# A change to a kernel

A Trainium2 kernel in raw Bass. Each change is traced through the code before it is run; then its result is given, and at the end why.

## The inputs

From the reference program:

~~~python
D_MODEL = 1024
BATCH = 1
SEQ = 256
DEPTH = 2
DEC_BATCH = 8
DEC_SEQ = 1
PAST_LEN = 256
PAGE_SIZE = 128
N_HEADS = 16
HEAD_DIM = D_MODEL // N_HEADS
MOBA_BLOCK = 256
MOBA_TOPK = 3
QUERY_CHUNK = 64
CONV_WIDTH = 31
D_FF = 2816
N_EXPERTS = 8
MOE_TOPK = 2
D_FF_EXPERT = 3584
EXPERT_GROUP = 128
N_ATTN_LAYERS = (DEPTH + 1) // 2
N_CONV_LAYERS = DEPTH // 2
LN_EPS = 1e-5
DEEPNORM_ALPHA = (2 * DEPTH) ** 0.25
DEEPNORM_BETA = (8 * DEPTH) ** -0.25
kernel_name = 'moba_conformer_moe_decoder_step'
~~~

The reference program's inputs, by name, type and shape:

~~~text
x_prompt: float32 [1, 256, 1024]
x_sample: float32 [8, 1, 1024]
cache_k: float32 [1, 20, 128, 16, 64]
cache_v: float32 [1, 20, 128, 16, 64]
state_conv: float32 [1, 8, 30, 1024]
page_table: int32 [8, 2]
c_prompt: float32 [1, 1024]
c_sample: float32 [8, 1024]
ada_w: float32 [2, 1024, 6144]
ada_b: float32 [2, 6144]
ln_g: float32 [2, 2, 1024]
ln_b: float32 [2, 2, 1024]
attn_w_qkv: float32 [1, 1024, 3072]
attn_w_o: float32 [1, 1024, 1024]
conv_w_pw1: float32 [1, 1024, 2048]
conv_b_pw1: float32 [1, 2048]
conv_w_dw: float32 [1, 31, 1024]
conv_b_dw: float32 [1, 1024]
conv_ln_g: float32 [1, 1024]
conv_ln_b: float32 [1, 1024]
conv_w_pw2: float32 [1, 1024, 1024]
conv_b_pw2: float32 [1, 1024]
ffn_w1: float32 [1, 1024, 2816]
ffn_w3: float32 [1, 1024, 2816]
ffn_w2: float32 [1, 2816, 1024]
moe_w_router: float32 [1, 1024, 8]
moe_b_router: float32 [1, 8]
moe_w1: float32 [1, 8, 1024, 3584]
moe_w3: float32 [1, 8, 1024, 3584]
moe_w2: float32 [1, 8, 3584, 1024]
~~~

## The kernel

This version passes the check below. Parts that the changes do not touch are left out, as marked.

~~~python
from contextlib import ExitStack
import concourse.bass as bass
from concourse import mybir
F32 = mybir.dt.float32
F32R = mybir.dt.float32r
I32 = mybir.dt.int32
U32 = mybir.dt.uint32
ALU = mybir.AluOpType
ACT = mybir.ActivationFunctionType
AX = mybir.AxisListType
P = 128
D = 1024
KC = D // P
TP = 256
NS = 8
T = TP + NS
TILES = ((0, 128), (128, 128), (256, NS))
H, HD = 16, 64
# ... lines 19 to 35 left out
ALPHA = float(4.0 ** 0.25)
EPS = 1e-5
MASKED = -1e30
RING = 7
SLOTW = 2048
UNITS = 2
UW = SLOTW // UNITS
# ... lines 43 to 48 stand in the diff
for _j in range(EJ + 1):
    _kinds = (["w1", "w3"] if _j < EJ else []) + (["w2"] if _j else [])
# ... lines 51 to 55 left out
def build(nc, x_prompt, x_sample, cache_k, cache_v, state_conv, page_table, c_prompt, c_sample,
# ... lines 57 to 61 left out
    with ctx:
        def sb(name, shape, dt=F32, at=ctx):
            return at.enter_context(nc.sbuf_tensor(name, shape, dt))
        sems = {}
        def ev(name):
            if name not in sems:
                sems[name] = ctx.enter_context(nc.semaphore(name))
            return sems[name]
        ring = sb("ring", [P, RING, SLOTW])
        xT = sb("xT", [P, KC, T])
# ... lines 72 to 76 left out
        zT = sb("zT", [P, KC, T])
        prm = sb("prm", [P, 512])
        adaT = sb("adaT", [P, 2, 48, 9])
        ident = sb("ident", [P, P])
        ones = sb("ones", [P, P])
        mean_w = sb("mean_w", [P, P])
        before = sb("before", [P, P])
# ... lines 84 to 90 left out
        rstd = sb("rstd", [P, T])
        t8 = sb("t8", [P, KC, NS])
# ... lines 93 to 101 left out
        banks = ctx.enter_context(nc.psum_tensor("banks", [P, 8, 512], F32))
# ... lines 103 to 105 left out
        def carve(start):
            at = [start]
            def take(n, parts=P):
                a = at[0]
                at[0] += n
                assert at[0] <= arena_end, at[0]
                return arena[0:parts, a:a + n]
# ... lines 113 to 164 left out
        dw_diag = C(DIAGS * P).rearrange("p (i n) -> p i n", i=DIAGS)
        u_p = C(D, CW - 1)
# ... lines 167 to 173 stand in the diff
        moe = ExitStack()
        x_hi2 = sb("x_hi2", [P, KC, 2, P], F32R, at=moe)
        x_lo2 = sb("x_lo2", [P, KC, 2, P], F32R, at=moe)
        g_hi2 = sb("g_hi2", [P, 2, 4, 2 * P], F32R, at=moe)
        g_lo2 = sb("g_lo2", [P, 2, 4, 2 * P], F32R, at=moe)
        x_hi, x_lo = x_hi2[:, :, 0, :], x_lo2[:, :, 0, :]
# ... lines 180 to 183 left out
        h_tok = sb("h_tok", [P, 3, D], at=moe)
# ... lines 185 to 188 left out
        dif = sb("dif", [P, 3], at=moe)
        edif = sb("edif", [P, 3], at=moe)
        gts = sb("gts", [P, 3, 2], at=moe)
        oh = sb("oh", [P, 2, 3, NE], at=moe)
        sel = sb("sel", [P, 3, NE], at=moe)
# ... lines 194 to 200 stand in the diff
        place = sb("place", [P, CANDS], at=moe)
        at_place = sb("at_place", [P, LIST, CANDS], at=moe)
        at_value = g2[:, 512:512 + LIST * CANDS].rearrange("p (l c) -> p l c", l=LIST)
        n_items = sb("n_items", [P, 4], I32, at=moe)
        column_of = sb("column_of", [P, LIST], I32, at=moe)
# ... lines 206 to 290 left out
        psum_filled, psum_drained = ev("psum_filled"), ev("psum_drained")
# ... lines 292 to 308 left out
        class Steps:
# ... lines 310 to 317 left out
            def add(self, sem, by):
                self.settle()
                self.eng.sem_inc(sem, by)
                self.n[id(sem)] = self.n.get(id(sem), 0) + by
            def reach(self, behind):
                self.eng.wait_ge(self.sem, self.n[id(self.sem)] - behind)
            def settle(self):
                for key, sem in self.open.items():
                    self.eng.wait_ge(sem, self.n[key])
                self.open = {}
            def announce(self, name):
                self.settle()
                self.eng.sem_inc(ev(name), 1)
        @block_.tensor
        def _(pe):
            def group(name):
                n = len(order)
                if n >= NBANK:
                    pe.wait_ge(psum_drained, n - NBANK + 1)
                order.append(name)
                where[name] = n
                return banks[:, n % NBANK, :]
            def filled(ins):
                ins.then_inc(psum_filled, 1)
            def slot_done(name):
                used[index[name]] = (psum_filled, len(order))
            def halves(name, k, m):
                i = (split_no[name] * UNITS + k // 4) % SPLITS
                cols = slice((k % 4) * 256 + m * P, (k % 4) * 256 + (m + 1) * P)
# ... lines 347 to 349 left out
            def dense(slots, x_hi, x_lo, behind=None):
                for s in slots:
                    wait_split(s)
                    for m in range(2):
                        bk = group((s, m))
                        for k in range(KC):
                            hi, lo = halves(s, k, m)
# ... lines 357 to 389 left out
            def turn(name, src, parts, n):
                for half in range(2):
                    bk = group((name, half))
                    for i in range(4):
                        mm = pe.transpose(bk[0:parts, i * P:(i + 1) * P], src(half * 4 + i), ident[:, :])
                    filled(mm)
            def mean_chunk(i, z, c):
                pe.wait_ge(ev("ln_chunk_ready"), KC * i + c + 1)
# ... lines 398 to 408 left out
            def norm(i, z, s, rest=(KC - 2, KC - 1), beside=()):
                for c in rest:
# ... lines 411 to 419 stand in the diff
                    ada_rows(*f)
            stat, stat2 = banks[:, 6, :], banks[:, 7, :]
            pe.wait_ge(ev("constants_ready"), 1)
            pe.wait_ge(ev("params_loaded"), 16 * 10)
            bk = group("prm")
# ... lines 425 to 466 left out
            for c in range(KC):
# ... lines 468 to 478 left out
                for hh in range(2):
                    r, cols = slice(hh * HD, (hh + 1) * HD), slice((2 * c + hh) * HD, (2 * c + hh + 1) * HD)
# ... lines 481 to 533 left out
            for cb in range(4):
                two = [group(("f2", cb, m)) for m in range(2)]
                for kb in range(3):
# ... lines 537 to 540 left out
                    for m in range(2):
                        for k in range(min(KC, FM - kb * KC)):
                            hi, lo = halves(name, k, m)
# ... lines 544 to 620 left out
            gT_b = banks[:, 6, :]
            gs_b = banks[:, 7, :]
            xT_b = banks[:, 2:4, :].rearrange("p b n -> p (b n)")
            def gather():
                for k in range(KC):
# ... lines 626 to 641 stand in the diff
                            if u == 0:
                                pe.wait_ge(ev("moe_g_lo_ready"), EJ * w + j + 1)
                            if u == 0 and j == 0:
                                pe.wait_ge(ev("moe_out_kept"), w + 1)
                            a = slice(u * P, (u + 1) * P)
# ... lines 647 to 666 left out
                        for jj in range(EJ):
                            if n == last_unit("w3", jj) + TURN:
                                pe.wait_ge(ev("moe_g_ready"), EJ * w + jj + 1)
                                if jj == 0:
                                    pe.wait_ge(ev("moe_y_added"), KC * w + 1)
# ... lines 672 to 678 left out
                for k in range(KC):
                    if k >= 2:
                        pe.wait_ge(ev("moe_y_added"), KC * w + k)
# ... lines 682 to 684 left out
            def gather_pair(d):
                pe.wait_ge(ev("pair_sel_ready"), d + 1)
                for k in range(KC):
                    bk = banks[:, k // 2, (k % 2) * 256:(k % 2) * 256 + 256]
                    for i, (t0, tn) in enumerate(TILES):
# ... lines 690 to 702 stand in the diff
                            if u == 0:
# ... lines 704 to 739 left out
                for k in range(KC):
                    if k >= 4:
                        pe.wait_ge(ev("pair_y_added"), KC * d + k - 2)
                    bk = banks[:, 4 + k % 4, 0:T]
                    pe.matmul(bk, out_sb[:, k * P:(k + 1) * P], gs_p[:, 0, :], start=True, stop=False)
                    pe.matmul(bk, out_p[:, k * P:(k + 1) * P], gs_p[:, 1, :], start=False, stop=True)\
# ... lines 746 to 754 stand in the diff
                n = where[name]
                act.wait_ge(psum_filled, n + 1)
                return banks[:, n % NBANK, :]
# ... lines 758 to 766 stand in the diff
            def split(name):
# ... lines 768 to 772 left out
                for u in range(UNITS):
                    o, e = u * UW, min((u + 1) * UW, size)
                    act.copy(w_hi[:, (q * UNITS + u) % SPLITS, 0:e - o], ring[:, n % RING, o:e]).then_inc(ev("w_hi_ready"), 1)
# ... lines 776 to 779 left out
            def operand(i):
                for half in range(2):
                    c = slice(4 * half, 4 * half + 4)
                    act.wait_ge(ev("h_part_ready"), 2 * i + half + 1)
                    act.copy(h_hi[:, c, :], hT[:, c, :]).then_inc(ev("h_hi_ready"), 1)
# ... lines 785 to 846 left out
            for m in range(KC):
# ... lines 848 to 851 left out
                act.activation(sgc[:, m % 2, :], bk[:, 0:T], ACT.Sigmoid,
                               bias=prm[:, PRM_PW1 + KC + m:PRM_PW1 + KC + m + 1]).then_inc(ev("sigmoid_ready"), 1)
# ... lines 854 to 861 left out
            for half in range(2):
                act.wait_ge(ev("conv_normed"), half + 1)
                for c in range(4 * half, 4 * half + 4):
                    last = act.activation(hT[:, c, :], ydw[:, c, :], ACT.Silu, scale=prm[:, PRM_CLG + c:PRM_CLG + c + 1],
                                          bias=prm[:, PRM_CLB + c:PRM_CLB + c + 1])
                    last.then_inc(ev("conv_silu_ready"), 1)
                act.wait_ge(ev("conv_silu_ready"), 4 * half + 4)
                act.copy(h_hi[:, 4 * half:4 * half + 4, :], hT[:, 4 * half:4 * half + 4, :]).then_inc(ev("h_hi_ready"), 1)
# ... lines 870 to 882 stand in the diff
            def tail(w):
                act.wait_ge(ev("moe_units_used"), EU * w + SPLITS + EU)
                act.copy(out_sb, out_b).then_inc(ev("moe_out_kept"), 1)
                gathered(w + 2)
            def expert(w, first=False):
                def unit_used(n):
                    act.wait_ge(ev("moe_units_used"), EU * w + SPLITS + n + 1)
                for n in range(EU):
# ... lines 891 to 895 left out
                    act.copy(w_hi[:, n % SPLITS, :], ring[:, pos_of(s), o:o + UW]).then_inc(ev("moe_hi_ready"), 1)
                    if n == SPLITS - 1 and not first:
                        tail(w - 1)
                    if first and n in (20, 28, 36):
                        i = (n - 20) // 8
                        tn = TILES[i][1]
                        act.copy(h_tok_hi[i][0:tn, :], h_tok[0:tn, i, :]).then_inc(ev("h_tok_hi_ready"), 1)
                    for j in range(EJ):
                        if n == last_unit("w1", j) + SPLITS - 1:
                            unit_used(last_unit("w1", j))
                            act.activation(g_tok[:, :], banks[:, 2 * (j % 2), :], ACT.Silu)\
                               .then_inc(ev("moe_silu_ready"), 1)
                        if n == last_unit("w3", j) + TURN + SPLITS - 1:
# ... lines 909 to 917 stand in the diff
                    if n % UNITS == 0:
# ... lines 919 to 921 left out
                    act.copy(w_hi[:, n % SPLITS, :], ring[:, pos_of(s), o:o + UW]).then_inc(ev("moe_hi_ready"), 1)
                    for j in range(EJ):
# ... lines 924 to 929 left out
                        if n == last_unit("w3", j) + SPLITS:
                            act.wait_ge(ev("pair_g_ready"), EJ * d + j + 1)
                            act.copy(g_hi2[:, j % 2, :, :].rearrange("p c n -> p (c n)"), g2[:, :]).then_inc(ev("pair_g_hi_ready"), 1)
                gathered_pair(d + 1)
                act.wait_ge(ev("moe_units_used"), EU * w + SPLITS + EU)
                act.copy(out_sb, out_b).then_inc(ev("pair_out_kept"), 1)
            def between(last):
                tail(last)
# ... lines 938 to 943 stand in the diff
            settle, announce = step.settle, step.announce
            taken = [0]
            def take(name):
                n = taken[0]
                assert order[n] == name, (order[n], name)
                taken[0] += 1
                dve.wait_ge(psum_filled, n + 1)
                return banks[:, n % NBANK, :]
            def drained(ins, by=1):
                step(ins, psum_drained, by)
            def ada_row(layer, j):
                bk = take(("ada", layer, j))
                drained(dve.tensor_copy(arow[(layer * 12 + j) % 4], bk[:, :]))
                announce("ada_row_kept")
                pending.append((layer, j))
            def ada_turn():
# ... lines 960 to 963 left out
                drained(dve.scalar_tensor_tensor(adaT[:, layer, 4 * j:4 * j + 4, :], bk[:, 0:36].rearrange("p (m n) -> p m n", n=9),
# ... lines 965 to 1014 left out
            def norm_modulate(n, z, g, b, i, beside=()):
                rstd_ready(n, z)
                for half in range(2):
# ... lines 1018 to 1026 left out
                    step(dve.tensor_tensor(hT[:, s, TP:T], t8[:, s, :], fuse_b[:, s, 1:9], ALU.add))
                    if i is not None:
                        announce("h_part_ready")
                if i is not None:
                    low_halves(i, 1)
                announce("h_ready")
                for f in beside:
                    ada_row(*f)
                affine(z, g, b, xT)
            def residual_start():
                settle()
                step(dve.tensor_scalar(zT[:, :, :], xT[:, :, :], ALPHA, None, ALU.mult))
                settle()
            def residual_chunk(layer, k, c, src, done):
                step(dve.tensor_tensor(t8[:, c, :], src[:, TP:T], adaT[:, layer, k * KC + c, 1:9], ALU.mult))
                done(dve.scalar_tensor_tensor(zT[:, c, 0:TP], src[:, 0:TP], col(layer, k, c), zT[:, c, 0:TP], ALU.mult, ALU.add))
                settle()
                step(dve.tensor_tensor(zT[:, c, TP:T], zT[:, c, TP:T], t8[:, c, :], ALU.add), ev("ln_chunk_ready"))
            def rstd_ready(i, z):
# ... lines 1046 to 1053 stand in the diff
                settle()
            def affine(z, g, b, out):
                for c in range(KC):
                    step(dve.tensor_scalar(out[:, c, :], z[:, c, :], prm[:, g + c:g + c + 1], prm[:, b + c:b + c + 1],
                                           ALU.mult, ALU.add))
                announce("ln_done")
            def norm(i, z, g, b, out):
                rstd_ready(i, z)
                for c in (slice(0, 4), slice(4, 8)):
                    step(dve.tensor_tensor(z[:, c, :], z[:, c, :], rstd[:, :].unsqueeze(1).to_broadcast([P, 4, T]), ALU.mult))
                    if out is None:
                        announce("conv_normed")
                settle()
                if out is None:
                    announce("ln_done")
                else:
                    affine(z, g, b, out)
            dve.wait_ge(ev("constants_ready"), 1)
            bk = take("prm")
            step(dve.tensor_copy(prm[:, 0:208], bk[:, 0:208]))
            drained(dve.tensor_copy(prm[:, 256:504], bk[:, 256:504]))
# ... lines 1075 to 1101 left out
            for i, (t0, tn) in enumerate(TILES):
                for half in range(2):
                    bk = take((("v_tok", i), half))
                    cols = slice(half * 512, (half + 1) * 512)
                    drained(dve.tensor_copy(v_tok[:, i, cols] if i < 2 else v_s[:, cols], bk[0:tn, :]))
            announce("v_ready")
            for i, (t0, tn) in enumerate(TILES):
                for half in range(2):
                    bk = take((("k_tok", i), half))
                    cols = slice(half * 512, (half + 1) * 512)
# ... lines 1112 to 1259 left out
            def tap(j, c):
                ins = dve.scalar_tensor_tensor(ydw[:, c, 0:TP], up[:, c, j:j + TP], w_dw(j, c), ydw[:, c, 0:TP], ALU.mult, ALU.add)
# ... lines 1262 to 1322 left out
            for c in range(KC):
                bk = take((("p2", c // 2), c % 2))
                drained(dve.tensor_scalar(tmp_c, bk[:, 0:T], prm[:, PRM_PW2 + c:PRM_PW2 + c + 1], None, ALU.add))
# ... lines 1326 to 1335 left out
            def select(n, w):
                dve.wait_ge(moe_step, n)
                for i in range(3):
                    last = dve.tensor_scalar(sel_t[:, i, :], iota_slot[:, :], rank_c[:, i:i + 1], None, ALU.is_equal)
                    if i == 2:
                        last.then_inc(ev("moe_sel_ready"), 1)
# ... lines 1342 to 1349 stand in the diff
            settle()
            bk = take("logits")
            for i, (t0, tn) in enumerate(TILES):
                (drained if i == 2 else step)(dve.tensor_copy(logit[0:tn, i, :], bk[0:tn, 8 * i:8 * i + 8]))
# ... lines 1354 to 1369 left out
            dve.wait_ge(ev("gate_exps_ready"), 1)
# ... lines 1371 to 1381 left out
                                              ALU.mult, ALU.add))
# ... lines 1383 to 1392 stand in the diff
                                              ALU.add, ALU.mult))
# ... lines 1394 to 1401 left out
            drained(dve.tensor_scalar(listed[:, ITEMS + 1:], counts[:, 1:NE], float(P), None, ALU.is_gt))
            settle()
            for i, (t0, tn) in enumerate(TILES):
                step(dve.tensor_scalar(rank_w[0:tn, i, 0:NE], rank_w[0:tn, i, 0:NE], -1.0, None, ALU.add))
            settle()
            dve.tensor_copy(rank_c[:, :], rank_w[:, :, 0]).then_inc(moe_step, 1)
            select(1, 0)
            step(dve.tensor_copy(scan[:, 0, CANDS:], listed[:, :]))
            settle()
            a = 0
            while 1 << a < CANDS:
# ... lines 1413 to 1439 left out
                step(dve.tensor_scalar(rank_w[:, :, g * NE:(g + 1) * NE], rank_w[:, :, 0:NE], float(-P * g), None, ALU.add))
# ... lines 1441 to 1448 stand in the diff
                gathered(w + 2)
                for k in range(KC):
                    dve.wait_ge(ev("moe_y_filled"), KC * w + k + 1)
                    if k == 0:
                        dve.wait_ge(ev("moe_y_added"), KC * w + 1)
                    dve.tensor_tensor(zT[:, k, :], zT[:, k, :], banks[:, 6 + k % 2, 0:T], ALU.add)\
                       .then_inc(ev("moe_y_added"), 1)
            def expert(w, first=False):
                for n in range(EU):
                    s, o = n // UNITS, (n % UNITS) * UW
                    dve.wait_ge(ev("moe_hi_ready"), EU * w + n + 1)
                    dve.tensor_tensor(w_lo[:, n % SPLITS, :], ring[:, pos_of(s), o:o + UW],
                                      w_hi[:, n % SPLITS, :].bitcast(F32), ALU.subtract).then_inc(ev("moe_lo_ready"), 1)
# ... lines 1462 to 1498 left out
            def select_pair(d, w):
# ... lines 1500 to 1510 left out
                for g in range(2):
                    for i in range(3):
                        last = dve.tensor_scalar(gsel_p[:, g, i, :], iota_slot[:, :], rank_p[:, g, i:i + 1], gate_p[:, i:i + 1],
# ... lines 1514 to 1523 stand in the diff
                    dve.wait_ge(ev("moe_hi_ready"), EU * w + n + 1)
                    dve.tensor_tensor(w_lo[:, n % SPLITS, :], ring[:, pos_of(s), o:o + UW],
                                      w_hi[:, n % SPLITS, :].bitcast(F32), ALU.subtract).then_inc(ev("moe_lo_ready"), 1)
                    if n == 4 + SPLITS + 1:
                        dve.wait_ge(ev("pair_gs_filled"), d + 1)
                        dve.tensor_copy(gs_p[:, :, :], banks[:, 4:6, 0:T]).then_inc(ev("pair_gs_kept"), 1)
                    if n == 30:
                        select_pair(d + 1, w + 1)
                    for j in range(EJ):
# ... lines 1533 to 1537 left out
                        if n == last_unit("w3", j) + SPLITS:
                            dve.wait_ge(ev("pair_g_hi_ready"), EJ * d + j + 1)
                            g_j = g_hi2[:, j % 2, :, :].rearrange("p c n -> p (c n)")
                            dve.tensor_tensor(g_lo2[:, j % 2, :, :].rearrange("p c n -> p (c n)"), g2[:, :], g_j.bitcast(F32),
                                              ALU.subtract).then_inc(ev("pair_g_lo_ready"), 1)
                gathered_pair(d + 1)
                dve.wait_ge(ev("moe_units_used"), EU * w + SPLITS + EU)
                dve.tensor_copy(out_p[:, :], banks[:, 6:8, :].rearrange("p b n -> p (b n)")).then_inc(ev("pair_out_kept"), 1)
                for k in range(KC):
                    dve.wait_ge(ev("pair_y_filled"), KC * d + k + 1)
                    dve.tensor_tensor(zT[:, k, :], zT[:, k, :], banks[:, 4 + k % 4, 0:T], ALU.add).then_inc(ev("pair_y_added"), 1)
            dve.sem_inc(ev("moe_gsel_parts"), 2)
            def between(last):
                tail(last)
                dve.sem_inc(ev("pair_y_added"), 1)
                select_pair(0, last + 1)
# ... lines 1554 to 1573 stand in the diff
            sp.dma_start(c_rows[1:9, :], c_sample).then_inc(ev("c_loaded"), 16)
            sp.dma_start(pages_sb[:, :], page_table.rearrange("(o n) g -> o (n g)", o=1)).then_inc(ev("pages_loaded"), 16)
            for dst, src in (
# ... lines 1577 to 1586 left out
                sp.dma_start(dst, src).then_inc(ev("params_loaded"), 16)
            sp.dma_start(kx_tok, x_prompt[0].rearrange("(i p) d -> p i d", p=P)).then_inc(ev("x_loaded"), 16)
            sp.dma_start(kx_s[0:NS, :], x_sample[:, 0, :]).then_inc(ev("x_loaded"), 16)
            sp.dma_start(wr[:, :, :], moe_w_router[0].rearrange("(k p) e -> p k e", p=P)).then_inc(ev("router_loaded"), 16)
            sp.dma_start(br[:, :], moe_b_router).then_inc(ev("router_loaded"), 16)
            def ring_free(n):
                if n >= RING:
                    name, _loads, who = stream[n - RING]
                    if who == "dve":
                        sp.wait_ge(ev("key_slots_used"), name[1] + 1)
# ... lines 1597 to 1601 left out
            for n, (_name, loads, _who) in enumerate(stream):
                ring_free(n)
                for at, width, kn, src, page in loads:
                    if page is None:
                        dst = ring[:, n % RING, at:at + width].rearrange("p (k n) -> p k n", k=kn)
                    else:
# ... lines 1608 to 1613 left out
                        dst = ring[:, n % RING, at:at + width]
                        src = src[bass.ds(phys, 1)].rearrange("o s h d -> (o s) (h d)")
                    sp.dma_start(dst, src).then_inc(slot_sem[n % RING], 16)
            def expert_load(e, s):
                kind, j, part = EXPERT_SLOTS[s]
# ... lines 1619 to 1623 left out
                dst = ring[:, pos_of(s), :].rearrange("p (k n) -> p k n", n=src.shape[-1])
                sp.dma_start(dst, src).then_inc(slot_sem[pos_of(s)], 16)
            def expert(e, w, s):
                sp.wait_ge(ev("moe_lo_ready"), EU * w + UNITS * (s - RING + 1))
# ... lines 1628 to 1634 left out
            sp.wait_ge(ev("moe_list_ready"), 1)
            items = sp.value_load(n_items[0:1, 0:1], min_val=NE, max_val=MAX_ITEMS)
            with sp.Fori(1, MAX_ITEMS) as w:
                with sp.If(items > w):
                    e = sp.value_load(expert_of[0:1, bass.ds(w, 1)], min_val=0, max_val=NE - 1)
# ... lines 1640 to 1650 stand in the diff
            def do(ins):
                step(ins)
                step.settle()
            do(pool.memset(ident[:, :], 0.0))
            do(pool.affine_select(out=ident[:, :], in_=ident[:, :], compare_op=ALU.not_equal, fill=1.0,
# ... lines 1656 to 1682 left out
            for m, pattern, mult in ((e8, [[-H, NS]], 1), (e8T, [[1, P]], -H)):
                do(pool.memset(m, 1.0))
                do(pool.affine_select(out=m, in_=m, compare_op=ALU.is_ge, fill=0.0, base=0, pattern=pattern,
                                      channel_multiplier=mult))
                do(pool.affine_select(out=m, in_=m, compare_op=ALU.is_ge, fill=0.0, base=H - 1,
# ... lines 1688 to 1695 stand in the diff
            pool.wait_ge(ev("v_ready"), 1)
            store(nv_prompt[0, 0].rearrange("(i p) h d -> p i (h d)", p=P), v_tok)
# ... lines 1698 to 1701 left out
            pool.wait_ge(ev("ln_done"), 2)
            for i in range(2):
                pool.dma_start(st_rows[0:120, i, :], state_conv[0].rearrange("n j d -> (n j) d")[120 * i:120 * (i + 1), :])\
                    .then_inc(ev("state_loaded"), 16)
# ... lines 1706 to 1711 stand in the diff
_INS = ['x_prompt', 'x_sample', 'cache_k', 'cache_v', 'state_conv', 'page_table', 'c_prompt', 'c_sample',
        'ada_w', 'ada_b', 'ln_g', 'ln_b', 'attn_w_qkv', 'attn_w_o', 'conv_w_pw1', 'conv_b_pw1', 'conv_w_dw',
# ... lines 1714 to 1736 left out
~~~

## The check

Each version is built for the chip and then run in the instruction-level simulator with its race detector on. The run must end, and the outputs must be finite and agree with the reference within bounds. A version can fail by a data race, a semaphore race, a deadlock, NaN or inf, wrong values, a read of memory that it has not written, or a refusal by the build. The simulator fills memory that was never written with NaN and refuses most reads of bytes that still belong to an earlier tile.

## Change 1, to the kernel above

~~~diff
--- before.py
+++ after.py
@@ -43,6 +43,7 @@
 SPLITS = 4
 AHEAD = SPLITS // UNITS
 TURN = 2
+PARTS = 4
 NBANK = 6
 PRM_LNG, PRM_LNB, PRM_PW1, PRM_BDW, PRM_CLG, PRM_CLB, PRM_PW2, PRM_DW = 96, 128, 160, 176, 184, 192, 200, 256
 EXPERT_SLOTS = []
@@ -167,7 +168,7 @@
         u_s = C(D, NS)
         pre.close()
         ffn = ExitStack()
-        _below = sb("_below_g", [P, KC * T], at=ffn)
+        sb("norm_and_gate_rows", [P, KC * T], at=ffn)
         g_hi_f = sb("g_hi_f", [P, FM, T], F32R, at=ffn)
         g_lo_f = sb("g_lo_f", [P, FM, T], F32R, at=ffn)
         ffn.close()
@@ -194,7 +195,6 @@
         rank_w = sb("rank_w", [P, 3, ITEMS + 1], at=moe)
         gate_w = sb("gate_w", [P, 3, ITEMS + 1], at=moe)
         rank_c = sb("rank_c", [P, 3], at=moe)
-        rank_n = sb("rank_n", [P, 3], at=moe)
         gate_c = sb("gate_c", [P, 3], at=moe)
         listed = sb("listed", [P, CANDS], at=moe)
         scan = sb("scan", [P, 2, 2 * CANDS], at=moe)
@@ -411,9 +411,9 @@
                     mean_chunk(i, z, c)
                 for f in beside[:1]:
                     ada_rows(*f)
-                for half in range(2):
-                    pe.wait_ge(ev("ln_squares_ready"), 2 * i + half + 1)
-                    for c in range(4 * half, 4 * half + 4):
+                for part in range(PARTS):
+                    pe.wait_ge(ev("ln_squares_ready"), PARTS * i + part + 1)
+                    for c in range(KC)[part * KC // PARTS:(part + 1) * KC // PARTS]:
                         mm = pe.matmul(stat2[:, 0:T], mean_w[:, :], s[:, c, :], start=(c == 0), stop=(c == KC - 1))
                 mm.then_inc(ev("stats_filled"), 1)
                 for f in beside[1:]:
@@ -626,16 +626,18 @@
                     for i, (t0, tn) in enumerate(TILES):
                         mm = pe.matmul(xT_b[:, k * P:(k + 1) * P], h_tok[0:tn, i, k * P:(k + 1) * P], sel_t[0:tn, i, :],
                                        start=(i == 0), stop=(i == 2))
-                mm.then_inc(ev("moe_x_filled"), 1)
+                    if k % 4 == 3:
+                        mm.then_inc(ev("moe_x_filled"), 1)
             pe.wait_ge(psum_drained, len(order))
             pe.sem_inc(ev("moe_units_used"), SPLITS)
             pe.wait_ge(ev("moe_sel_ready"), 1)
             gather()
             def expert(w, first=False):
-                pe.wait_ge(ev("moe_x_lo_ready"), w + 1)
                 for s, (kind, j, part) in enumerate(EXPERT_SLOTS):
                     for u in range(2 * part, 2 * part + UNITS):
                         n = s * UNITS + u % UNITS
+                        if n in (0, 2):
+                            pe.wait_ge(ev("moe_x_lo_ready"), 2 * w + 1 + n // 2)
                         pe.wait_ge(ev("moe_lo_ready"), EU * w + n + 1)
                         hi, lo = w_hi[:, n % SPLITS, :], w_lo[:, n % SPLITS, :]
                         if kind == "w2":
@@ -690,13 +692,15 @@
                         for j, h in enumerate((h_tok_hi[i], h_tok_lo[i])):
                             mm = pe.matmul(bk, h[0:tn, k * P:(k + 1) * P], sel_p[0:tn, i, :, :].rearrange("p g n -> p (g n)"),
                                            start=(i == 0 and j == 0), stop=(i == 2 and j == 1))
-                mm.then_inc(ev("pair_x_filled"), 1)
+                    if k % 4 == 3:
+                        mm.then_inc(ev("pair_x_filled"), 1)
             def pair(d, w):
-                pe.wait_ge(ev("pair_x_lo_ready"), d + 1)
                 out_p_b = [out_b, banks[:, 6:8, :].rearrange("p b n -> p (b n)")]
                 for s, (kind, j, part) in enumerate(EXPERT_SLOTS):
                     for u in range(2 * part, 2 * part + UNITS):
                         n = s * UNITS + u % UNITS
+                        if n in (0, 2):
+                            pe.wait_ge(ev("pair_x_lo_ready"), 2 * d + 1 + n // 2)
                         pe.wait_ge(ev("moe_lo_ready"), EU * w + n + 1)
                         hi, lo = w_hi[:, n % SPLITS, :], w_lo[:, n % SPLITS, :]
                         if kind == "w2":
@@ -746,9 +750,13 @@
                       .then_inc(ev("pair_y_filled"), 1)
             passes(pe, expert, pair, lambda last: gather_pair(0))
             norm(4, zT, hT, range(KC))
-            pe.wait_ge(ev("y_ready"), 1)
-            for i, (t0, tn) in enumerate(TILES):
-                turn(("y", i), lambda c: xT[:, c, t0:t0 + tn], tn, 2)
+            for half in range(2):
+                pe.wait_ge(ev("y_ready"), half + 1)
+                for i, (t0, tn) in enumerate(TILES):
+                    bk = group(("y", half, i))
+                    for c in range(4):
+                        mm = pe.transpose(bk[0:tn, c * P:(c + 1) * P], xT[:, 4 * half + c, t0:t0 + tn], ident[:, :])
+                    filled(mm)
         @block_.scalar
         def _(act):
             def see(name):
@@ -758,9 +766,9 @@
             def free(name):
                 act.wait_ge(psum_drained, where[name] + 1)
             def norm(i, z, s):
-                for half in range(2):
-                    c = slice(4 * half, 4 * half + 4)
-                    act.wait_ge(ev("ln_centered"), 2 * i + half + 1)
+                for part in range(PARTS):
+                    c = slice(part * KC // PARTS, (part + 1) * KC // PARTS)
+                    act.wait_ge(ev("ln_centered"), PARTS * i + part + 1)
                     act.activation(s[:, c, :], z[:, c, :], ACT.Square).then_inc(ev("ln_squares_ready"), 1)
                 act.wait_ge(ev("stats_filled"), 2 * i + 2)
                 act.activation(std[:, :], banks[:, 7, 0:T], ACT.Sqrt, bias=eps_t[:, 0:1]).then_inc(ev("ln_std_ready"), 1)
@@ -870,13 +878,20 @@
             for j in range(4):
                 split_behind(("p2", j))
             norm(3, zT[:, :, :], sq)
-            act.wait_ge(ev("top_ready"), 1)
-            act.activation(edif[:, :], dif[:, :], ACT.Exp).then_inc(ev("gate_exps_ready"), 1)
+            for i, (t0, tn) in enumerate(TILES):
+                for half in range(2):
+                    bk = see((("h_tok", i), half))
+                    act.copy(h_tok[0:tn, i, half * 512:(half + 1) * 512], bk[0:tn, :]).then_inc(ev("h_tok_kept"), 1)
+                if i == 0:
+                    act.wait_ge(ev("top_ready"), 1)
+                    act.activation(edif[:, :], dif[:, :], ACT.Exp).then_inc(ev("gate_exps_ready"), 1)
             out_b = banks[:, 4:6, :].rearrange("p b n -> p (b n)")
             xT_b = banks[:, 2:4, :].rearrange("p b (k n) -> p (b k) n", n=P)
             def gathered(n):
-                act.wait_ge(ev("moe_x_filled"), n)
-                act.copy(x_hi, xT_b).then_inc(ev("moe_x_hi_ready"), 1)
+                for half in range(2):
+                    c = slice(4 * half, 4 * half + 4)
+                    act.wait_ge(ev("moe_x_filled"), 2 * n - 1 + half)
+                    act.copy(x_hi[:, c, :], xT_b[:, c, :]).then_inc(ev("moe_x_hi_ready"), 1)
             act.wait_ge(ev("u_stored"), 32)
             act.sem_inc(ev("moe_out_kept"), 1)
             gathered(1)
@@ -909,9 +924,10 @@
                             act.wait_ge(ev("moe_gT_filled"), EJ * w + j + 1)
                             act.copy(g_hi[:, j % 2, :], banks[:, 6, :]).then_inc(ev("moe_g_hi_ready"), 1)
             def gathered_pair(d):
-                act.wait_ge(ev("pair_x_filled"), d + 1)
-                act.copy(x_hi2[:, :, :, :].rearrange("p k g n -> p (k g n)"), banks[:, 0:4, :].rearrange("p b n -> p (b n)"))\
-                   .then_inc(ev("pair_x_hi_ready"), 1)
+                for half in range(2):
+                    act.wait_ge(ev("pair_x_filled"), 2 * d + half + 1)
+                    act.copy(x_hi2[:, 4 * half:4 * half + 4, :, :].rearrange("p k g n -> p (k g n)"),
+                             banks[:, 2 * half:2 * half + 2, :].rearrange("p b n -> p (b n)")).then_inc(ev("pair_x_hi_ready"), 1)
             def pair(d, w):
                 for n in range(EU):
                     s = n // UNITS
@@ -938,6 +954,9 @@
                 gathered_pair(0)
             passes(act, expert, pair, between)
             norm(4, zT[:, :, :], hT[:, :, :])
+            for half in range(2):
+                for i, (t0, tn) in enumerate(TILES):
+                    act.copy(h_tok[0:tn, i, half * 512:(half + 1) * 512], see(("y", half, i))[0:tn, :]).then_inc(ev("y_tok_ready"), 1)
         @block_.vector
         def _(dve):
             step = Steps(dve, ev("vector_step"))
@@ -1046,8 +1065,9 @@
                 settle()
                 dve.wait_ge(ev("stats_filled"), 2 * i + 1)
                 mean = banks[:, 6, 0:T]
-                for c in (slice(0, 4), slice(4, 8)):
-                    step(dve.tensor_tensor(z[:, c, :], z[:, c, :], mean.unsqueeze(1).to_broadcast([P, 4, T]), ALU.subtract),
+                for part in range(PARTS):
+                    c = slice(part * KC // PARTS, (part + 1) * KC // PARTS)
+                    step(dve.tensor_tensor(z[:, c, :], z[:, c, :], mean.unsqueeze(1).to_broadcast([P, KC // PARTS, T]), ALU.subtract),
                          ev("ln_centered"))
                 dve.wait_ge(ev("ln_std_ready"), i + 1)
                 step(dve.reciprocal(rstd[:, :], std[:, :]))
@@ -1342,8 +1362,6 @@
                     else:
                         last.then_inc(ev("moe_sel_parts"), 1)
             dve.wait_ge(ev("u_stored"), 32)
-            step(dve.tensor_scalar(xT[:, :, :], xT[:, :, :], ALPHA, None, ALU.mult))
-            step(dve.memset(zT[:, :, :], 0.0), ev("moe_y_added"))
             step(dve.memset(logit[:, :, :], 0.0))
             step(dve.memset(rank_w[:, :, :], -1.0))
             step(dve.memset(gate_w[:, :, :], 0.0))
@@ -1383,10 +1401,12 @@
             settle()
             for g in range(1, GROUPS):
                 step(dve.tensor_copy(gate_w[:, :, g * NE:(g + 1) * NE], gate_w[:, :, 0:NE]))
-            for i, (t0, tn) in enumerate(TILES):
+            step(dve.tensor_scalar(xT[:, :, :], xT[:, :, :], ALPHA, None, ALU.mult))
+            for i in range(3):
                 for half in range(2):
-                    bk = take((("h_tok", i), half))
-                    drained(dve.tensor_copy(h_tok[0:tn, i, half * 512:(half + 1) * 512], bk[0:tn, :]))
+                    take((("h_tok", i), half))
+                    dve.wait_ge(ev("h_tok_kept"), 2 * i + half + 1)
+                    step.add(psum_drained, 1)
             bk = take("ranks")
             for i, (t0, tn) in enumerate(TILES):
                 step(dve.scalar_tensor_tensor(rank_w[0:tn, i, 0:NE], bk[0:tn, 8 * i:8 * i + 8], 1.0, sel[0:tn, i, :],
@@ -1441,8 +1461,11 @@
             announce("moe_list_ready")
             xT_b = banks[:, 2:4, :].rearrange("p b (k n) -> p (b k) n", n=P)
             def gathered(n):
-                dve.wait_ge(ev("moe_x_hi_ready"), n)
-                dve.tensor_tensor(x_lo, xT_b, x_hi.bitcast(F32), ALU.subtract).then_inc(ev("moe_x_lo_ready"), 1)
+                for half in range(2):
+                    c = slice(4 * half, 4 * half + 4)
+                    dve.wait_ge(ev("moe_x_hi_ready"), 2 * n - 1 + half)
+                    dve.tensor_tensor(x_lo[:, c, :], xT_b[:, c, :], x_hi[:, c, :].bitcast(F32), ALU.subtract)\
+                       .then_inc(ev("moe_x_lo_ready"), 1)
             dve.sem_inc(ev("moe_gsel_ready"), 1)
             gathered(1)
             def tail(w):
@@ -1514,10 +1537,11 @@
                                                  ALU.is_equal, ALU.mult)
                 last.then_inc(ev("pair_gsel_ready"), 1)
             def gathered_pair(d):
-                dve.wait_ge(ev("pair_x_hi_ready"), d + 1)
-                x = x_hi2[:, :, :, :].rearrange("p k g n -> p (k g n)")
-                dve.tensor_tensor(x_lo2[:, :, :, :].rearrange("p k g n -> p (k g n)"), banks[:, 0:4, :].rearrange("p b n -> p (b n)"),
-                                  x.bitcast(F32), ALU.subtract).then_inc(ev("pair_x_lo_ready"), 1)
+                for half in range(2):
+                    dve.wait_ge(ev("pair_x_hi_ready"), 2 * d + half + 1)
+                    hi, lo = (x[:, 4 * half:4 * half + 4, :, :].rearrange("p k g n -> p (k g n)") for x in (x_hi2, x_lo2))
+                    dve.tensor_tensor(lo, banks[:, 2 * half:2 * half + 2, :].rearrange("p b n -> p (b n)"), hi.bitcast(F32),
+                                      ALU.subtract).then_inc(ev("pair_x_lo_ready"), 1)
             def pair(d, w):
                 for n in range(EU):
                     s, o = n // UNITS, (n % UNITS) * UW
@@ -1554,20 +1578,20 @@
                 gathered_pair(0)
             passes(dve, expert, pair, between)
             dve.drain()
+            step(dve.tensor_tensor(t8[:, :, :], zT[:, :, TP:T], adaT[:, 1, 5 * KC:6 * KC, 1:9], ALU.mult))
+            settle()
             for c in range(KC):
-                step(dve.tensor_tensor(t8[:, c, :], zT[:, c, TP:T], adaT[:, 1, 5 * KC + c, 1:9], ALU.mult))
                 step(dve.scalar_tensor_tensor(zT[:, c, 0:TP], zT[:, c, 0:TP], col(1, 5, c), xT[:, c, 0:TP], ALU.mult, ALU.add))
-            settle()
-            step(dve.tensor_tensor(zT[:, :, TP:T], xT[:, :, TP:T], t8[:, :, :], ALU.add))
-            settle()
-            dve.sem_inc(ev("ln_chunk_ready"), KC)
-            norm(4, zT[:, :, :], PRM_LNG + 3 * KC, PRM_LNB + 3 * KC, xT)
-            dve.sem_inc(ev("y_ready"), 1)
-            for i, (t0, tn) in enumerate(TILES):
-                for half in range(2):
-                    bk = take((("y", i), half))
-                    drained(dve.tensor_copy(h_tok[0:tn, i, half * 512:(half + 1) * 512], bk[0:tn, :]))
-                announce("y_tok_ready")
+                step(dve.tensor_tensor(zT[:, c, TP:T], xT[:, c, TP:T], t8[:, c, :], ALU.add), ev("ln_chunk_ready"))
+            rstd_ready(4, zT[:, :, :])
+            for half in range(2):
+                s = slice(4 * half, 4 * half + 4)
+                step(dve.tensor_tensor(zT[:, s, :], zT[:, s, :], rstd[:, :].unsqueeze(1).to_broadcast([P, 4, T]), ALU.mult))
+                settle()
+                for c in range(4 * half, 4 * half + 4):
+                    g, b = PRM_LNG + 3 * KC + c, PRM_LNB + 3 * KC + c
+                    step(dve.tensor_scalar(xT[:, c, :], zT[:, c, :], prm[:, g:g + 1], prm[:, b:b + 1], ALU.mult, ALU.add))
+                announce("y_ready")
         @block_.sync
         def _(sp):
             sp.dma_start(c_rows[0:1, :], c_prompt).then_inc(ev("c_loaded"), 16)
@@ -1640,11 +1664,13 @@
                     for s in range(ES):
                         expert(e, w, s)
                 sp.nop()
-            for i, (t0, tn) in enumerate(TILES):
-                sp.wait_ge(ev("y_tok_ready"), i + 1)
-                dst = y_prompt[0, t0:t0 + tn, :] if i < 2 else y_sample[:, 0, :]
-                sp.dma_start(dst, h_tok[0:tn, i, :]).then_inc(ev("y_stored"), 16)
-            sp.wait_ge(ev("y_stored"), 16 * 3)
+            for half in range(2):
+                cols = slice(half * 512, (half + 1) * 512)
+                for i, (t0, tn) in enumerate(TILES):
+                    sp.wait_ge(ev("y_tok_ready"), 3 * half + i + 1)
+                    dst = y_prompt[0, t0:t0 + tn, cols] if i < 2 else y_sample[:, 0, cols]
+                    sp.dma_start(dst, h_tok[0:tn, i, cols]).then_inc(ev("y_stored"), 16)
+            sp.wait_ge(ev("y_stored"), 16 * 6)
         @block_.gpsimd
         def _(pool):
             step = Steps(pool, ev("pool_step"))
@@ -1688,8 +1714,7 @@
                                       pattern=[[-pattern[0][0], pattern[0][1]]], channel_multiplier=-mult))
             for h in range(H):
                 do(pool.memset(slope8[:, h:h + 1], 8.0 * 2.0 ** (-8.0 * (h + 1) / H)))
-            for _i in range(1):
-                pool.sem_inc(ev("constants_ready"), 1)
+            pool.sem_inc(ev("constants_ready"), 1)
             def store(dst, src, name="kv_stored"):
                 pool.dma_start(dst, src).then_inc(ev(name), 16)
             store(nc_sample[0, :, 0:CW - 2, :], state_conv[0, :, 1:CW - 1, :], "state_stored")
@@ -1706,6 +1731,8 @@
             pool.wait_ge(ev("u_tok_ready"), 1)
             store(nc_prompt[0, 0], u_p, "u_stored")
             store(nc_sample[0, :, CW - 2, :], u_s, "u_stored")
+            pool.wait_ge(ev("ln_done"), 4)
+            pool.memset(zT[:, :, :], 0.0).then_inc(ev("moe_y_added"), 1)
             pool.wait_ge(ev("state_stored"), 16)
             pool.wait_ge(ev("kv_stored"), 64)
             pool.wait_ge(ev("u_stored"), 32)
~~~

### Trace

1. Hunks in order.
- `PARTS = 4` is added, a filler tensor is renamed, and `rank_n` (12 bytes per partition) is removed.
- PE, ACT and DVE norms go from 2 to 4 parts on `ln_squares_ready` and `ln_centered`.
- `gather` and `gather_pair` increment `moe_x_filled` and `pair_x_filled` twice. The ACT and DVE `gathered` and `gathered_pair` loops split into halves, and PE waits at units 0 and 2.
- The final y transposes become six `("y", half, i)` groups, copied by ACT.
- The `h_tok` PSUM copies move from DVE to ACT, with a new semaphore `h_tok_kept`.
- The `xT` scaling moves later on DVE, and the `zT` memset moves to Pool behind `ln_done` 4.
- The last residual signals `ln_chunk_ready` per chunk. SP stores six pieces, and `constants_ready` loses its one-trip loop.

2. Norm counts. DVE issues four subtracts, each incrementing `ln_centered`. For i=0, ACT waits 1, 2, 3, 4 with slices 0:2, 2:4, 4:6, 6:8. For i=2 it waits 9..12, and for i=4 it waits 17..20. PE waits the same values on `ln_squares_ready`; `range(KC)[part * KC // PARTS:...]` gives c = 0,1 up to 6,7, so start falls at 0 and stop at 7. The broadcast shape [P, 2, T] matches the slice. All printed users go through these helpers, so the counts agree.

3. Single gather. k=0..3 fill bank 2 and k=4..7 fill bank 3, because each k takes 128 columns. ACT `gathered(1)` waits 1 then 2, and `gathered(w + 2)` with w=0 waits 3 then 4. DVE waits the same on `moe_x_hi_ready`. PE expert w=0 waits `moe_x_lo_ready` 1 at n=0 and 2 at n=2; w=1 waits 3 and 4. Could ACT read bank 2 while PE writes bank 2? The increment comes at k=3, the last write there, and the remaining writes go to bank 3. Could a unit before n=2 use k>=4? A unit is 1024 columns. ACT reads a full 512-column bank for the gate, so a unit holds two k rows, and units 0 and 1 reach k=3 at most.

4. Could PE's early start strike bank 3 while DVE still subtracts from it? For j=0, ACT's Silu reads `banks[:, 2 * (j % 2), :]`, which is bank 0. The j=1 bank comes after n=2, where PE waits for the second half. The exact matmul destinations are left out, but this read points away from bank 3.

5. Pair gather. Banks are `k // 2`, so half 0 is banks 0 and 1 and half 1 is banks 2 and 3; `banks[:, 2 * half:2 * half + 2, :]` matches. For d=0 the waits are 1, 2 on ACT and DVE; PE waits 1 at n=0 and 2 at n=2. For d=1 they are 3, 4. Do units 0 and 1 of a pair write banks 2 or 3? Lines 704 to 739 are left out, so their bank choice is not visible. If a first w1 output of the second member stood in bank 2, it would meet ACT and DVE reads of that bank. The printed lines do not show such a write.

6. `h_tok` handover. With logits at group n, the six h_tok groups are n+1 to n+6. The last needs `psum_drained` ≥ n+2-1 = n+1, which the logits drain gives. ACT copies i=0, then waits `top_ready`, which needs logits and none of the h_tok copies. DVE waits `gate_exps_ready`, then for each group waits `h_tok_kept` 1..6 and calls `step.add(psum_drained, 1)`. No cycle appears. PE's `pe.wait_ge(psum_drained, len(order))` thus still covers the h_tok writes before `gather`. ACT's own later read of `h_tok` follows `moe_x_filled`, so its write is complete.

7. Does ACT write `h_tok` before the u stores have read the reused memory? Formerly DVE wrote it after `dve.wait_ge(ev("u_stored"), 32)`. ACT's own wait on `u_stored` comes after the new copies. For i=1 and 2, `top_ready` comes from DVE after its wait, which closes them. The i=0 copies have only `psum_filled`; the printed PE waits allow that fill without the logits drain. So the order rests on whether `h_tok[:, 0, :]` overlaps `u_p` or `u_s`. Before `h_tok` stand x_hi2, x_lo2, g_hi2 and g_lo2, 8192 bytes each, plus lines 180 to 183, unseen. `u_p` and `u_s` come last in the carve behind `dw_diag`, whose start and size are unseen. The overlap cannot be formed; this stays open as a possible race.

8. Pool memset of `zT`. `ln_done` is announced once per norm: 0, 1, the conv norm 2 and norm 3. So 4 follows the last affine read of `zT`, with a settle before the increment. PE and ACT reads of `zT` precede it through `stats_filled` and `ln_std_ready`. The first reader afterwards, `tail(0)`, waits `moe_y_added` ≥ 1, which only Pool can supply before DVE's own increments. SBUF memset is legal on Pool.

9. `xT` scaling. It now sits after the gate copies; the affine writes were settled before `ln_done`. The next readers printed are the final residual after `dve.drain()`. One scaling remains, so the value is unchanged.

10. Final residual. `t8` is computed whole and settled. Per chunk, the write to columns 0:TP is followed by the TP:T write carrying `ln_chunk_ready`. PE waits 33..40, reading both parts. Is the first write covered? The Trainium skill gives VectorE a strict FIFO and a pipe drain between operations, though it calls that drain no same-engine visibility fence. Here the semaphore of the later instruction fires on its completion, and the passing `select_pair` likewise increments only on its last write for another engine.

11. Output. DVE scales a half of `zT`, settles, writes `xT` and announces `y_ready` 1 then 2. PE transposes four chunks per group. Group waits reach only drains already made, since six groups fill six banks. ACT copies 512 columns with `see`, incrementing `y_tok_ready` 1..6 in the order SP waits (3·half+i+1). SP's total 16·6 matches six DMAs. `h_tok` had its last MoE reader before norm 4.

12. Remaining names. The removed `rank_n` has no printed user. The removed DVE `moe_y_added` increment is replaced by Pool's.

13. Weighing. Counts and lengths agree everywhere printed. The riskiest new access is ACT's `h_tok[0:tn, 0, ...]` write ahead of its `u_stored` wait, a data race only if it shares bytes with the late carve; next is the pair's early start in banks 2 and 3. The first has no printed closing line for i=0. For the moved zeroing, `pool.wait_ge(ev("ln_done"), 4)` closes the matter. The forecast leans to a pass, with a data race as the alternative.

Verdict before the run: it passes the check (chance of passing: 62 in 100).

### Result

The version passed the check.

## Why change 1 passed

A near version failed with a data race:

~~~text
RaceCondition: Single-core race (core 0)
READ(h_tok) without proper synchronization with prior op WRITE(h_tok) which is DVE instruction #1913, but this READ is only synchronized with DVE instructions through #1912. The current op is SDMA packets on HWDGE queue of SP (qSPDynamicHW) engines 0,1,2,3,4,5,6,7,8,9,10,11,12,13,14,15 (#495 on engine 0).
Prior Instruction I-13990 : DVE TensorCopy wait:S[psum_filled]>=272 out=[dt.float32@h_tok_set:[[3072, 128], [1, 512]]] in=[dt.float32@banks_set+512:[[4096, 128], [1, 512]]]  update:S[psum_drained]++1
[cut]
~~~

From that version to this one (the hunks that bear on the fault; 14 others are left out):

~~~diff
--- before.py
+++ after.py
@@ -948,4 +955,7 @@
             passes(act, expert, pair, between)
             norm(4, zT[:, :, :], hT[:, :, :])
+            for half in range(2):
+                for i, (t0, tn) in enumerate(TILES):
+                    act.copy(h_tok[0:tn, i, half * 512:(half + 1) * 512], see(("y", half, i))[0:tn, :]).then_inc(ev("y_tok_ready"), 1)
         @block_.vector
         def _(dve):
@@ -1392,9 +1402,10 @@
             for g in range(1, GROUPS):
                 step(dve.tensor_copy(gate_w[:, :, g * NE:(g + 1) * NE], gate_w[:, :, 0:NE]))
+            step(dve.tensor_scalar(xT[:, :, :], xT[:, :, :], ALPHA, None, ALU.mult))
             for i in range(3):
                 for half in range(2):
                     take((("h_tok", i), half))
                     dve.wait_ge(ev("h_tok_kept"), 2 * i + half + 1)
-                    dve.sem_inc(psum_drained, 1)
+                    step.add(psum_drained, 1)
             bk = take("ranks")
             for i, (t0, tn) in enumerate(TILES):
@@ -1575,11 +1584,13 @@
                 step(dve.scalar_tensor_tensor(zT[:, c, 0:TP], zT[:, c, 0:TP], col(1, 5, c), xT[:, c, 0:TP], ALU.mult, ALU.add))
                 step(dve.tensor_tensor(zT[:, c, TP:T], xT[:, c, TP:T], t8[:, c, :], ALU.add), ev("ln_chunk_ready"))
-            norm(4, zT[:, :, :], PRM_LNG + 3 * KC, PRM_LNB + 3 * KC, xT)
-            dve.sem_inc(ev("y_ready"), 1)
-            for i, (t0, tn) in enumerate(TILES):
-                for half in range(2):
-                    bk = take((("y", i), half))
-                    drained(dve.tensor_copy(h_tok[0:tn, i, half * 512:(half + 1) * 512], bk[0:tn, :]))
-                announce("y_tok_ready")
+            rstd_ready(4, zT[:, :, :])
+            for half in range(2):
+                s = slice(4 * half, 4 * half + 4)
+                step(dve.tensor_tensor(zT[:, s, :], zT[:, s, :], rstd[:, :].unsqueeze(1).to_broadcast([P, 4, T]), ALU.mult))
+                settle()
+                for c in range(4 * half, 4 * half + 4):
+                    g, b = PRM_LNG + 3 * KC + c, PRM_LNB + 3 * KC + c
+                    step(dve.tensor_scalar(xT[:, c, :], zT[:, c, :], prm[:, g:g + 1], prm[:, b:b + 1], ALU.mult, ALU.add))
+                announce("y_ready")
         @block_.sync
         def _(sp):
@@ -1654,9 +1665,11 @@
                         expert(e, w, s)
                 sp.nop()
-            for i, (t0, tn) in enumerate(TILES):
-                sp.wait_ge(ev("y_tok_ready"), i + 1)
-                dst = y_prompt[0, t0:t0 + tn, :] if i < 2 else y_sample[:, 0, :]
-                sp.dma_start(dst, h_tok[0:tn, i, :]).then_inc(ev("y_stored"), 16)
-            sp.wait_ge(ev("y_stored"), 16 * 3)
+            for half in range(2):
+                cols = slice(half * 512, (half + 1) * 512)
+                for i, (t0, tn) in enumerate(TILES):
+                    sp.wait_ge(ev("y_tok_ready"), 3 * half + i + 1)
+                    dst = y_prompt[0, t0:t0 + tn, cols] if i < 2 else y_sample[:, 0, cols]
+                    sp.dma_start(dst, h_tok[0:tn, i, cols]).then_inc(ev("y_stored"), 16)
+            sp.wait_ge(ev("y_stored"), 16 * 6)
         @block_.gpsimd
         def _(pool):
~~~

The fragile place is the count kept by `Steps`. Per the code, `settle` waits for `self.n[key]`, and `add` raises the semaphore and that count together.

With the h_tok copies on ACT, DVE still owes `psum_drained` six increments (3 tiles × 2 halves). The near version gave them with `dve.sem_inc(psum_drained, 1)`, which `n` never sees. Every later settle on `psum_drained` then aims six too low.

The message fits. DVE #1913, waiting `psum_filled>=272`, is group 271, in bank 271 % 6 = 1 (offset 512). It writes `h_tok` at offset 0, so it is y tile 0, half 0. Assuming one drain per earlier group, the semaphore already stood at 271 while `n` was 265. After the two tile copies `n` is 267, so `announce("y_tok_ready")` passes its wait at once. SP's DMA then reads while the copy is ordered only through #1912.

Here `step.add(psum_drained, 1)` keeps `n` true. Independently, the y copies moved to ACT, where each carries `.then_inc(ev("y_tok_ready"), 1)`, and SP waits `3 * half + i + 1`. The message names the race. The miscount comes from the code, and either change alone against this race is not run. The Trainium skill asks that an increment sit on the producing instruction, which the ACT copies do.

The trace in hindsight. The forecast was right. Step 11 decided the output path: ACT increments on each copy and SP's six waits match. Step 6 quotes `step.add(psum_drained, 1)` and checks for a cycle and that PE's wait covers the h_tok writes. It does not ask whether `settle`'s count stays equal to the semaphore, which is what failed in the near version.

No step of the trace is shown to be false.

Steps 4, 5, 6 and 7 rested partly on left-out lines: matmul destinations, the pair's banks, the source of `top_ready` and the carve addresses. The run reported no race, so the doubts of steps 5 and 7 did not arise in the simulator; whether by distinct bytes or by an unprinted wait is not shown. The chip stays unsettled.

To carry over. When copies move to another engine and the old engine still raises their semaphore, check that each increment also enters the count its later `settle` waits for; and check that the data's ready signal sits on the copying instruction or a later compute instruction of the same engine, or follows a wait or an explicit drain that covers it.
